# A change to a kernel

A Trainium2 kernel in Tile. Each change is traced through the code before it is run; then its result is given, and at the end why.

## The inputs

From the reference program:

~~~python
D_MODEL = 2048
BATCH = 1
SEQ = 256
DEPTH = 1
DEC_BATCH = 8
DEC_SEQ = 4
PAST_LEN = 2048
PAGE_SIZE = 128
EXPAND = 2
D_MIX = EXPAND * D_MODEL
D_RET = D_MIX // 2
D_RWKV = D_MIX - D_RET
RET_HEADS = 8
RET_HEAD_DIM = D_RET // RET_HEADS
RWKV_HEAD_DIM = 64
RWKV_HEADS = D_RWKV // RWKV_HEAD_DIM
DECAY_LORA = max(32, int(round(1.8 * math.sqrt(D_RWKV) / 32)) * 32)
A_LORA = DECAY_LORA
RET_CHUNK = 128
ROPE_THETA = 10000.0
NORM_EPS = 1e-6
GN_EPS = 1e-5
RWKV_GN_EPS = 64e-5
RET_Q = 0
RET_K = RET_Q + D_RET
RET_V = RET_K + D_RET
RET_G = RET_V + D_RET
RW_R = RET_G + D_RET
RW_K = RW_R + D_RWKV
RW_V = RW_K + D_RWKV
RW_G = RW_V + D_RWKV
RW_WD = RW_G + D_RWKV
RW_AD = RW_WD + DECAY_LORA
N_IN = RW_AD + A_LORA
N_SHIFT = 3 * D_RWKV + DECAY_LORA + A_LORA
kernel_name = 'hymba_retention_rwkv7_adaln_step'
_first_inputs = setup_inputs
_narrow_inputs = setup_inputs
~~~

The reference program's inputs, by name, type and shape:

~~~text
x_prompt: float32 [1, 256, 2048]
x_sample: float32 [8, 4, 2048]
c_prompt: float32 [1, 2048]
c_sample: float32 [8, 2048]
state_ret: float32 [1, 8, 8, 256, 256]
state_rwkv: float32 [1, 8, 32, 64, 64]
state_shift: float32 [1, 8, 2048]
norm_w: float32 [1, 2048]
w_ada: float32 [1, 2048, 6144]
b_ada: float32 [1, 6144]
w_in: float32 [1, 2048, 16576]
mu_shift: float32 [1, 6336]
w0_decay: float32 [1, 2048]
w2_decay: float32 [1, 96, 2048]
a0: float32 [1, 2048]
a2: float32 [1, 96, 2048]
k_k: float32 [1, 2048]
k_a: float32 [1, 2048]
r_k: float32 [1, 32, 64]
ln_x_w: float32 [1, 2048]
ln_x_b: float32 [1, 2048]
w_out: float32 [1, 4096, 2048]
final_norm_w: float32 [2048]
~~~

## The kernel

This version passes the check below. Parts that the changes do not touch are left out, as marked.

~~~python
import math
from contextlib import ExitStack
import numpy as np
import concourse.bass as bass
import concourse.tile as tile
from concourse import mybir
from concourse._compat import with_exitstack
F32 = mybir.dt.float32
F32R = mybir.dt.float32r
AF = mybir.ActivationFunctionType
ALU = mybir.AluOpType
AX = mybir.AxisListType
PSUM = bass.MemoryType.PSUM
P = 128
D = 2048
KT = D // P
TP = 256
NB = 8
TS = 4
NS = NB * TS
NR = TP + NS
# ... lines 22 to 24 left out
NH = NB + NR
# ... lines 26 to 31 left out
CH = 32
HB = CH // 2
NC = TP // CH
# ... lines 35 to 52 left out
    same = (s // TS) == (t // TS)
# ... lines 54 to 67 left out
    live = (p % 32) < 8
# ... lines 69 to 96 left out
):
# ... lines 98 to 100 left out
    MUL, ADD, SUB = ALU.mult, ALU.add, ALU.subtract
    ctx.enter_context(tc.manual_schedule())
    cp = ctx.enter_context(tc.tile_pool(name="cp", bufs=1))
    wp = ctx.enter_context(tc.tile_pool(name="wp", bufs=1))
# ... lines 105 to 108 left out
    mx = ctx.enter_context(tc.tile_pool(name="mx", bufs=1))
    rw_ctx = ctx.enter_context(ExitStack())
    rwp = rw_ctx.enter_context(tc.tile_pool(name="rw", bufs=1))
    hp_ctx = ctx.enter_context(ExitStack())
    hp_ = hp_ctx.enter_context(tc.tile_pool(name="hp", bufs=1, side="right"))
    def tps(name):
        return ptp.tile([P, 512], F32, tag="tp", name=name)
    def mm(out, lhsT, rhs, start=True, stop=True):
        T.matmul(out, lhsT, rhs, start=start, stop=stop)
    def tt(eng, out, in0, in1, op):
        eng.tensor_tensor(out=out, in0=in0, in1=in1, op=op)
    def stt(out, in0, scalar, in1, op0, op1):
        V.scalar_tensor_tensor(out=out, in0=in0, scalar=scalar, in1=in1, op0=op0, op1=op1)
# ... lines 122 to 132 left out
    hs2 = [slice(0, 64), slice(64, 128)]
    ha2 = [slice(0, 32), slice(64, 96)]
# ... lines 135 to 146 left out
    modS = rwp.tile([P, 32, 9], F32, tag="on", name="modS")
# ... lines 148 to 155 left out
    class Ctx:
        def __init__(self):
            self.done, self.urgent, self.dep = {}, False, 0.0
        def ready(self):
            return max(self.done.values(), default=0.0)
    clk = {"PE": 0.0, "DVE": 0.0, "ACT": 0.0, "POOL": 0.0, "DMA": 0.0}
    cur = [Ctx()]
    LAT = 0.2
    SAME = 0.12
    def account(eng, cost):
        c = cur[0]
        t = max([clk[eng], clk["PE"]] + [v if e != eng else v - LAT + c.dep for e, v in c.done.items() if eng != "PE"])
        clk[eng] = t + cost
        if eng == "PE":
            recent.append((t, cost * weight[0]))
# ... lines 171 to 196 left out
    def c_pool(name, a, k):
        n = free(k["out"] if "out" in k else a[0])
        if k.get("op") == ALU.pow:
            pow_end[0] = max(clk["POOL"], cur[0].ready()) + n * 0.182
# ... lines 201 to 210 left out
    V, S = Eng("DVE", nc.vector, c_dve), Eng("ACT", nc.scalar, c_act)
    G, T = Eng("POOL", nc.gpsimd, c_pool), Eng("PE", nc.tensor, c_pe)
    active, flags = [], {}
    pow_end = [0.0]
    IY = 1
    SP = 99
    SPC = 1.2
    BM = 0.8
    PM = 1.5
    def pool_free():
        return max(clk["POOL"], pow_end[0] + PM)
    LIM = {"DVE": 2, "ACT": 2}
# ... lines 223 to 229 stand in the diff
    def load_of_pe():
        since = clk["PE"] - WIN
# ... lines 232 to 238 stand in the diff
                break
            if max(item[1].ready(), item[2]) > now + EARLY:
# ... lines 241 to 252 stand in the diff
        while not all(n in flags for n in names):
            yield
        cur[0].done["flag"] = max(flags[n] for n in names)
        yield
    def pace(us=0.7):
        cur[0].done["DMA"] = clk["PE"] + us
        yield
    def dma(us):
        clk["DMA"] = max(clk["DMA"], clk["PE"]) + us
        return clk["DMA"] + 2.2
    def drain(*names):
        n0 = 0
        while not all(n in flags for n in names):
            tick(True)
            clk["PE"] += 0.2
            n0 += 1
            assert n0 < 20000, (names, [(i[0].__name__, i[0].gi_frame.f_lineno) for i in active], sorted(map(str, flags)))
    RAW, SPL, AHEAD, GR = 6, 4, 3, 3
    blocks = []
    PB = 0.3
    VC = 1.0
    HOL = 0
    SLK = 1
    ADA_TAGS = ("b4", "vkt", "s0b", "s0b", "AR", "BKt", "SC", "BK", "UV", "XR")
    class Block:
        def __init__(self, src, slots, after=None, before=None, is_split=True, width=512):
            self.src, self.slots, self.after = src, slots, ({} if after is None else after)
            self.before, self.is_split, self.width = before, is_split, width
            self.raw = self.hi = self.lo = None
            self.step, self.free, self.ticks, self.tag, self.at = 0, 1e9, 1, None, (0, 2)
        def load(self):
            if self.tag is None:
                self.raw = wp.tile([P, 512], F32, tag="raw", name="raw", bufs=RAW)
            else:
                self.raw = mx.tile([P, 1024], F32, tag=self.tag, name="raw", bufs=ADA_TAGS.count(self.tag))
            k = self.src.shape[0] // P
            load(out=self.raw[:, :self.width].rearrange("p (k c) -> p k c", k=k),
                 in_=self.src.rearrange("(k p) c -> p k c", p=P))
            self.there = dma(self.width * 1.43e-3)
        def prep(self, step, slack=False):
            self.step = step + 1
            if not self.is_split:
                return
            a = slice(0, self.width)
            old, cur[0] = cur[0], Ctx()
            if step == 0:
                self.hi = wp.tile([P, 512], F32R, tag="hi", name="whi", bufs=SPL)
                S.copy(self.hi[:, a], self.raw[:, a])
            else:
                self.lo = wp.tile([P, 512], F32R, tag="lo", name="wlo", bufs=SPL)
                pool = clk["DVE"] > clk["PE"] + VC and pool_free() < clk["PE"] + PB
                tt(G if pool else V, self.lo[:, a], self.raw[:, a], self.hi[:, a].bitcast(F32), SUB)
                self.free = cur[0].ready()
            cur[0] = old
    def wblocks(src, ncol, kgroups, widths, rhs, n, evacs, before=None, spare=None, kc=2, merge=True):
        accs = [None] * len(widths)
        out = []
        last = len(kgroups) - 1
        for ki, k0 in enumerate(kgroups):
            slots, after = [], {}
            blk = Block(src[k0 * P:(k0 + kc) * P], slots, after, before if ki == 0 else None, width=kc * ncol)
# ... lines 314 to 317 left out
            elif ki == 0 and merge:
                held, seq, blk.at = mine[1], mine[0], (0, 1)
            elif ki == 1 and merge:
                seq, blk.at = mine[0] + held + mine[1], (4, 5)
            else:
                seq, blk.at = mine[0] + mine[1], (0, 2)
            def slot(part, ki=ki):
                for b, k, j, k2, kind in part:
# ... lines 326 to 332 left out
                    mm(accs[j][:w, :n], (b.lo if kind == 2 else b.hi)[:, a], rl if kind == 1 else rh,
                       start=first, stop=(ki == last and k2 == kc - 1 and kind == 2))
            for i in range(0, len(seq), GR):
                slots.append(lambda part=seq[i:i + GR], slot=slot: slot(part))
            if ki == last:
                for j in range(len(widths)):
                    after[(3 * kc // GR) * (j + 1) - 1] = (lambda j=j: evacs(j, accs[j]))
            out.append(blk)
# ... lines 341 to 343 left out
    def feed(n):
        while loaded[0] < n:
            b = blocks[loaded[0]]
            q, lim = ring.setdefault(b.tag, []), RAW if b.tag is None else ADA_TAGS.count(b.tag)
            if len(q) >= lim and q[-lim].free > clk["PE"] + HOL:
                break
            q.append(b)
            b.load()
            loaded[0] += 1
    def go(final=False):
        i = go.pos
        n = len(blocks)
        while i < n:
# ... lines 357 to 360 left out
            while b.step < 2:
                b.prep(b.step)
            clk["PE"] = max(clk["PE"], b.there)
# ... lines 364 to 366 left out
            for s in range(m):
                b.slots[s]()
                if s in b.after:
                    old, cur[0] = cur[0], Ctx()
                    cur[0].done["PE"] = clk["PE"] + LAT
                    b.after[s]()
                    cur[0] = old
                t, left = i + 1, AHEAD
                while t < n and (not blocks[t].is_split or blocks[t].step == 2):
                    left -= blocks[t].is_split
                    t += 1
                if (t < n and blocks[t].raw is not None and (left > 1 or left == 1 and s in b.at) and
                        blocks[t].there < clk["PE"] + SOON):
                    blocks[t].prep(blocks[t].step, left <= SLK)
                if s == m - 1:
# ... lines 382 to 388 stand in the diff
    ada_done, ada_tag = [], [0]
    def ada_blocks(n):
        out, box = [], {}
        per = 4 if n < 16 else 2
        nb = KT // per
        for kb in range(nb):
            blk = Block(w_ada[0, kb * per * P:(kb + 1) * per * P, n * 256:(n + 1) * 256], [], {}, None, False,
                        per * 256)
            if n < 16:
                blk.tag = ADA_TAGS[ada_tag[0] % len(ADA_TAGS)]
                ada_tag[0] += 1
            def slot(kb=kb, blk=blk):
                k0 = per * kb
                if k0 == 0 or per == 2 and kb % 2 == 0:
                    box["ps"] = tps("adaps")
                ps = box["ps"]
                for k in range(k0, k0 + per):
                    mm(ps[32 * (k % 4):32 * (k % 4) + 32, 0:256], cT[:, 9 * k:9 * k + 32],
                       blk.raw[:, (k - k0) * 256:(k - k0 + 1) * 256],
                       start=(k < 4 or per == 2), stop=(k >= KT - 4 or per == 2))
                old, cur[0] = cur[0], Ctx()
                cur[0].done["PE"] = clk["PE"] + LAT
                if kb == (1 if per == 2 else nb - 1):
                    if ada_done:
                        drain(ada_done[-1])
                    ada_done.append(("ada", n))
                    box["sb"] = mx.tile([P, 256], F32, tag="adasb", name="adasb")
# ... lines 416 to 418 left out
                if kb == nb - 1:
                    spawn(fin(cur[0].ready()))
                cur[0] = old
            blk.slots.append(slot)
            blk.ticks = (kb % 2) if per == 2 else 4 if kb == nb - 1 else 0
            out.append(blk)
        def fin(t):
            cur[0].done["sb"] = t
            yield
            ps2 = tps("adat")
            for f in range(2):
                mm(ps2[:, 16 * f:16 * f + 9], box["sb"][:, f * P:(f + 1) * P], K("selada"))
            src = ps2[:, 0:32].rearrange("p (f i) -> p f i", f=2)[:, :, 0:9]
            bia = pt1[:, 2 * n:2 * n + 2].unsqueeze(2).to_broadcast([P, 2, 9])
            dst = modS[:, 2 * n:2 * n + 2, :] if n < 16 else modG[:, 2 * n - 32:2 * n - 30, :]
            if n // 8 == 1:
                stt(dst, src, 1.0, bia, ADD, ADD)
                nw = pt1[:, 48 + 2 * (n - 8):50 + 2 * (n - 8)].unsqueeze(2).to_broadcast([P, 2, 9])
                tt(V, dst, dst, nw, MUL)
            else:
                tt(V, dst, src, bia, ADD)
            flag(("ada", n))
        return out
    c9h = [mx.tile([9, 1024], F32, tag=t, name="c9") for t in ("AR", "BKt")]
# ... lines 443 to 449 left out
    pr1 = mx.tile([P, P], F32, tag="kf", name="pr1")
    pr2 = mx.tile([96, P], F32, tag="khi", name="pr2")
    xt = [yf[:, 0:D], yf[:, D:2 * D]]
    xs, ssr = yf[0:NS, 2 * D:3 * D], yf[0:NB, 3 * D:4 * D]
# ... lines 454 to 472 left out
        th = mx.tile([9, 1024], F32, tag="SC", name="th")
# ... lines 474 to 491 left out
            junk = mx.tile([P, 1024], F32, tag="BK" if hh else "UV", name="junk")
# ... lines 493 to 505 left out
    def hnorm(k):
        f = slice(k * P, (k + 1) * P)
        ps = tps("hps")
        T.transpose(ps[:, C_PR:C_PR + P], xt[0][:, f], idn)
        T.transpose(ps[:, C_PR + P:C_PR + 2 * P], xt[1][:, f], idn)
        T.transpose(ps[:, C_SM:C_SM + NS], xs[:, f], idn[0:NS, 0:NS])
        T.transpose(ps[:, 0:NB], ssr[:, f], idn[0:NB, 0:NB])
        hf = rwp.tile([P, NH], F32, tag="wc", name="hf", bufs=2)
        S.copy(hf[:, 0:NB], ps[:, 0:NB])
        ts(V, hf[:, C_PR:C_SM], ps[:, C_PR:C_SM], modS[:, 16 + k, 0:1], modS[:, k, 0:1], MUL, ADD)
        sv = bb(hf[:, C_SM:])
        tt(V, sv, bb(ps[:, C_SM:C_SM + NS]), modS[:, 16 + k, 1:9].unsqueeze(2).to_broadcast([P, NB, TS]), MUL)
        tt(V, sv, sv, modS[:, k, 1:9].unsqueeze(2).to_broadcast([P, NB, TS]), ADD)
        S.copy(Hhi[:, k, :], hf)
        tt(V, Hlo[:, k, :], hf, Hhi[:, k, :].bitcast(F32), SUB)
        G.tensor_copy(HS[:, k, 0:1], hf[:, C_SM - 1:C_SM])
        G.tensor_copy(HS[:, k, 1:9], sv[:, :, TS - 1])
    def h_gen(k):
        yield from wait(("ada", k // 2), ("ada", 8 + k // 2))
        hnorm(k)
        yield
        flag(("h", k))
    def mixed(acc, dst, w, mu, omu):
# ... lines 529 to 532 left out
        stt(dv[:, :, 0], acc[:w, 0:NB], mu, dv[:, :, 0], MUL, ADD)
    def w_tile(name, tag="wc"):
        return rwp.tile([P, NH], F32, tag=tag, name=name, bufs=2)[:, 0:NR]
# ... lines 536 to 543 left out
    def in_group(c0, shift, evacs, before=None, ncol=256, widths=(P, P), spare=None, merge=True):
        return wblocks(w_in[0, :, c0:c0 + ncol], ncol, KG, widths, shift_rhs if shift else plain_rhs,
                       NH if shift else NR, evacs, before, spare, merge=merge)
    def lora_evac(j, acc):
# ... lines 548 to 551 left out
        else:
            flag("lora")
    eps_ = []
    for i in range(2):
        ep = rwp.tile([P, NC, 33], F32, name=f"ep{i}")
        es = rwp.tile([P, NB, 5], F32, name=f"es{i}")
        V.memset(ep[:, :, 0:1], 1.0)
        V.memset(es[:, :, 0:1], 1.0)
        eps_.append((ep, es))
    keep = rwp.tile([P, NR], F32, name="keep")
    V.memset(keep, 1.0)
    V.memset(keep[:, 0:TP:CH], 0.0)
    V.memset(keep[:, TP:NR:TS], 0.0)
    def shift_gen():
        for g in range(4):
            ps = tps("shp")
            for i in range(4):
                T.transpose(ps[0:9, i * P:(i + 1) * P], HS[:, 4 * g + i, :], idn)
            so = mx.tile([9, 512], F32, tag="b4", name="sho")
            S.copy(so, ps[0:9, :])
            yield
            store(out=shift_p[0, :, g * 512:(g + 1) * 512], in_=so[0:1, :])
            store(out=shift_s[0, :, g * 512:(g + 1) * 512], in_=so[1:9, :])
            yield
    def rwkv_blocks(q):
        f0 = 256 * q
        PT = [2 * q, 2 * q + 1]
        B = {"q": q}
        col = lambda a, b: (lambda p: a[:, b + PT[p]:b + PT[p] + 1])
# ... lines 581 to 585 left out
        def before():
            if q > 0:
                drain(("bk", q - 1))
            B["w2"] = w2 = rwp.tile([LORA, 2, 256], F32, tag="w2", name="w2")
            load(out=w2[:, 0, :], in_=w2_decay[0, :, f0:f0 + 256])
            load(out=w2[:, 1, :], in_=a2[0, :, f0:f0 + 256])
            B["w2t"] = clk["PE"] + 6.0
            B["em"] = rwp.tile([P, 2, NR], F32, tag="em", name="em")
            B["ta"] = rwp.tile([P, 2, NR], F32, tag="ta", name="ta")
            B["dec"] = [rwp.tile([P, 16], F32, tag=f"dec{p}", name="dec", bufs=2) for p in range(2)]
            spawn(lora_gen(), 4)
            spawn(main_gen())
        def load_state():
            spawn(state_gen())
        def state_gen():
            if q > 0:
                yield from wait(("out", q - 1, 0), ("out", q - 1, 1))
            B["s0r"] = []
            for p in range(2):
                s0r = rwp.tile([P, NB, 2, 32], F32, tag=f"s0r{p}", name="s0r")
                for h in range(2):
                    for kh in range(2):
                        for vh in range(2):
                            load(out=s0r[64 * h + 32 * kh:64 * h + 32 * kh + 32, :, vh, :],
# ... lines 610 to 612 left out
                            yield from pace()
                B["s0r"].append(s0r)
            cur[0].done["DMA"] = t
            yield
            flag(("s0r", q))
        def evac(what):
            def f(j, acc):
                if what == "g":
                    silu2(sg[:, j, :], acc[:, :NR])
                else:
                    i = "rkv".index(what)
                    if what != "r" and j == 0:
                        if q > 0:
                            drain(("bps", q - 1))
                        B[what + "w"] = rwp.tile([P, 2, NR], F32, tag=what + "w", name=what + "w")
# ... lines 628 to 630 left out
                if j == 1:
                    flag((what, q))
            return f
        def lora_gen():
# ... lines 635 to 637 left out
            yield from wait("lora")
            if q > 0:
                yield from wait(("bps", q - 1))
# ... lines 641 to 652 left out
            for p in range(2):
# ... lines 654 to 662 left out
                V.tensor_copy(B["dec"][p][:, 0:8], ep[:, :, 32])
                V.tensor_copy(B["dec"][p][:, 8:16], es[:, :, 4])
            flag(("la", q))
        def main_gen():
            em, ta = B["em"], B["ta"]
            yield from wait(("k", q))
            kw = B["kw"]
            yield
            if q == 0:
                yield from shift_gen()
            sqs = []
            for p in range(2):
                sq = w_tile("sq", "wa")
                act(sq, kw[:, p], AF.Square, scale=kkc(p))
                sqs.append(sq)
            yield
            yield from head_sum(sqs, lambda p: sqs[p], True)
# ... lines 680 to 683 left out
            yield from wait(("la", q))
            if q > 0:
                yield from wait(("ops", q - 1))
            AR = mx.tile([P, 2, 9, 2, CH], F32, tag="AR", name="AR")
            for p in range(2):
                ep, es = eps_[p]
                stt(AR[:, p, 0:8, 0, :], c9(kkn[p][:, 0:TP]), -1.0, ep[:, :, 0:32], MUL, MUL)
                stt(bb(AR[:, p, 8, 0, :]), bb(kkn[p][:, TP:NR]), -1.0, es[:, :, 0:4], MUL, MUL)
                yield
            kps = []
            for p in range(2):
# ... lines 695 to 697 left out
                kps.append(kp)
                yield
                tt(V, kp, kp, kw[:, p], MUL)
            yield from wait(("r", q))
            for p in range(2):
                ep, es = eps_[p]
                tt(V, AR[:, p, 0:8, 1, :], c9(r[:, p, 0:TP]), ep[:, :, 1:33], MUL)
                tt(V, bb(AR[:, p, 8, 1, :]), bb(r[:, p, TP:NR]), es[:, :, 1:5], MUL)
                yield
            BK = mx.tile([P, 2, 9, 2, CH], F32, tag="BK", name="BK")
            for p in range(2):
                stt(BK[:, p, :, 0, :], c9(ta[:, p]), 0.5, c9(em[:, p]), MUL, MUL)
                tt(V, BK[:, p, :, 1, :], c9(kps[p]), c9(em[:, p]), MUL)
                yield
                stt(kps[p], r[:, p], rkc(p), kps[p], MUL, MUL)
            flag(("bk", q))
            BKt = mx.tile([P, 2, 9, 64], F32, tag="BKt", name="BKt")
            SC = mx.tile([P, 2, 9, 64], F32, tag="SC", name="SC")
            UV = mx.tile([P, 2, 9, 64], F32, tag="UV", name="UV")
            B.update(AR=AR, BKt=BKt, SC=SC, UV=UV)
# ... lines 718 to 723 stand in the diff
                        for h in hs2:
                            mm(scp[h, 64 * (c - c0):64 * (c - c0) + 64], flat(BK[h, p, c]), flat(AR[h, p, c]))
                    n = c1 - c0
                    tt(V, SC[:, p, c0:c1, :], scp[:, 0:64 * n].rearrange("p (c t) -> p c t", t=64),
                       mk[:, m0:m0 + 64].unsqueeze(1).to_broadcast([P, n, 64]), MUL)
                yield from pace(SPC)
            B["zt"] = mx.tile([P, 1056], F32, tag="b4", name="zt")
            spawn(inv_gen(), 1)
            spawn(turn_gen(BK, BKt))
            yield from wait(("v", q))
            spawn(bonus_gen(kps))
            vw = B["vw"]
            for p in range(2):
                V.transpose(UV[:, p, :, 32:64], c9(vw[:, p, :]))
                yield
                for h in range(2):
                    S.copy(UV[quad(h, 1), p, :, 0:32], UV[quad(h, 0), p, :, 32:64])
                yield
            if q > 0:
                yield from wait(("xr", q - 1))
# ... lines 744 to 749 stand in the diff
                        for h in hs2:
                            v = slice(h.start + 32, h.stop)
                            mm(avp[h, 64 * (c - c0):64 * (c - c0) + 64], SC[v, p, c, :], UV[v, p, c, :])
                    act(XR[:, p, c0:c1, :].rearrange("p c k -> p (c k)"), avp[:, 0:64 * (c1 - c0)], AF.Copy,
# ... lines 754 to 762 stand in the diff
            hsh = rwp.tile([P, 2, 9], F32, tag="hsh", name="hsh")
            for p in range(2):
                tq = rwp.tile([P, NR], F32, tag="tq", name="tq")
                V.transpose(tq, src[p])
                V.tensor_reduce(out=hsum[:, p], in_=c9(tq), axis=AX.X, op=ADD)
            for b in range(4):
                V.tensor_copy(hsh[32 * b:32 * b + 32], hsum[32 * (b ^ 1):32 * (b ^ 1) + 32])
            tt(V, hsum, hsum, hsh, ADD)
            if norm:
                ts(V, hsum, hsum, 1e-24, None, ALU.max)
                yield
                tt(G, hsum, hsum, nhalf[:, 0:18].rearrange("p (a c) -> p a c", a=2), ALU.pow)
            yield
            for p in range(2):
                V.transpose(dst(p), hsum[:, p].unsqueeze(2).to_broadcast([P, 9, CH]))
        def bonus_gen(kps):
            vw = B["vw"]
            yield from head_sum(kps, lambda p: yd(p))
# ... lines 781 to 783 left out
            flag(("bps", q))
        def turn_gen(BK, BKt):
            for a in range(2):
                V.transpose(BKt[:, :, :, 32 * a:32 * a + 32], BK[:, :, :, a, :])
                yield
            for h in range(2):
                low, high = BKt[quad(h, 0), :, :, 32:64], BKt[quad(h, 1), :, :, 0:32]
                sw = B["zt"][96:128, 0:576].rearrange("t (p c k) -> t p c k", p=2, c=9)
# ... lines 792 to 795 left out
            flag(("bkt", q))
        def inv_gen():
            SC = B["SC"]
            cur[0].urgent = False
            zt = B["zt"]
            z = zt[0:32, 0:1024].rearrange("s (t b) -> s t b", b=32)
            xt_ = zt[64:96, 0:1024].rearrange("s (t b) -> s t b", b=32)
            xr_ = zt[0:32, 0:512].rearrange("t (s b) -> t s b", b=32)
            xbf = zt[32:64, 0:1024]
            x3 = xbf.rearrange("b (t s) -> b t s", s=CH)
            diag = zt[32:64].rearrange("b (a r) -> b a r", a=2)[:, :, 0:512].rearrange(
                "b a (t s) -> b a t s", s=CH)[:, :, :, 0:HB]
            itmp = rwp.tile([P, 256], F32, tag="itmp", name="itmp")
            for h in range(2):
                for p in range(2):
                    o = (2 * h + p) * 8
                    S.copy(z[:, :, o:o + 8].rearrange("s t c -> s c t"), SC[64 * h:64 * h + 32, p, 0:8, 0:CH])
# ... lines 813 to 815 left out
            G.memset(x3[:, HB:, 0:HB], 0.0)
            yield
            cur[0].dep = SAME
            for j in range(1, HB - 1):
# ... lines 820 to 822 left out
                tt(V, tv, diag[:, :, j + 1:, j:j + 1].to_broadcast(shape), diag[:, :, j:j + 1, 0:j].to_broadcast(shape), MUL)
# ... lines 824 to 826 left out
            cur[0].dep = 0.0
            V.transpose(xr_.rearrange("t s b -> t (s b)"), x3[:, :, 0:HB].rearrange("b t s -> b s t"))
            V.transpose(xt_.rearrange("s t b -> s (t b)"), xbf)
            B["WT"] = WT = rwp.tile([P, 2, NC, CH], F32, tag="WT", name="WT")
            MR = rwp.tile([P, 2 * NC, HB], F32, tag="MR", name="MR")
            wv = WT.rearrange("s p c t -> s (p c) t")
            yield
            for h in range(2):
# ... lines 835 to 848 stand in the diff
                    mm(ps[a.start:a.start + HB, HB * i:HB * i + HB], itmp[a, HB * i:HB * i + HB], wv[a, i, HB:])
            for a in ha2:
                a = slice(a.start, a.start + HB)
                V.tensor_copy(wv[a, :, HB:], ps[a, 0:256].rearrange("s (i t) -> s i t", t=HB))
            yield
            flag(("inv", q))
        def chain_gen():
            AR, BKt, UV, XR, WT, dec = B["AR"], B["BKt"], B["UV"], B["XR"], B["WT"], B["dec"]
# ... lines 857 to 875 stand in the diff
                    sn = rwp.tile([P, 64], F32, tag=f"S{p}", name=f"S{p}", bufs=2)
                    d = dec[p][:, c:c + 1]
                    if c == 0:
                        ts(V, sn, chs[p][:, 128:192], d, None, MUL)
                    else:
                        stt(sn, chs[p][:, 128:192], d, SP[p], MUL, ADD)
                    St[p] = sn
                    if c < NC - 1:
# ... lines 884 to 890 stand in the diff
                V.transpose(so, St[p])
                sos.append(so)
            spawn(so_gen(sos), 3)
            cur[0].urgent = False
        def so_gen(sos):
            for p in range(2):
                for h in range(2):
                    for kh in range(2):
# ... lines 899 to 902 left out
                        yield from pace()
        def state_out(p, s0r):
            for h in range(2):
                for kh in range(2):
                    for vh in range(2):
                        store(out=rwkv_s[0, :, 2 * PT[p] + h, 32 * vh:32 * vh + 32,
                                         32 * kh:32 * kh + 32].rearrange("b v k -> v b k"),
                              in_=s0r[64 * h + 32 * kh:64 * h + 32 * kh + 32, :, vh, :])
# ... lines 911 to 963 stand in the diff
                        for h in hs2:
                            mm(ops[h, 64 * (c - c0):64 * (c - c0) + 64], SC[h, p, c, :], UV[h, p, c, :])
                    xv = XR[:, p, c0:c1, :].rearrange("p c k -> p (c k)")
                    tt(V, xv, ops[:, 0:64 * (c1 - c0)], xv, ADD)
                yield from pace(SPC)
            flag(("ops", q))
            for p in range(2):
                for c in range(9):
                    V.bn_stats(bst[:, 9 * p + c], XR[:, p, c, :])
                yield
            mean, dif, var = gst[:, 0], gst[:, 1], gst[:, 2]
            tt(V, mean, bst[:, :, 1], bst[:, :, 4], ADD)
            tt(V, dif, bst[:, :, 1], bst[:, :, 4], SUB)
            tt(V, var, bst[:, :, 2], bst[:, :, 5], ADD)
# ... lines 978 to 981 left out
            ts(G, var, var, 1.0 / 64, 64e-5, MUL, ADD)
            tt(G, var, var, nhalf[:, 0:18], ALU.pow)
            yield
            for p in range(2):
                tt(V, XR[:, p], XR[:, p], gst[:, 0, 9 * p:9 * p + 9].unsqueeze(2).to_broadcast([P, 9, 64]), SUB)
                yield
            for p in range(2):
                o = XR[:, p]
                tt(V, o, o, gst[:, 2, 9 * p:9 * p + 9].unsqueeze(2).to_broadcast([P, 9, 64]), MUL)
                on = rwp.tile([P, NR], F32, tag="on", name="on")
# ... lines 992 to 997 left out
                if p == 1:
                    flag(("xr", q))
# ... lines 1000 to 1002 left out
            flag(("rw", q))
# ... lines 1004 to 1008 left out
    def rtile(shape, tag, bufs=1, dt=F32):
        return mx.tile(shape, dt, tag=tag, name=tag, bufs=bufs)
    qpt = rtile([P, 2, NB, 32], "qp")
# ... lines 1012 to 1014 left out
    def ret_blocks(h):
        f0 = 256 * h
        B = {}
# ... lines 1018 to 1053 left out
        def mix():
            dj, kdc, eps = K("dj"), K("kd"), K("eps")
            djs, kds, hl = K("djs"), K("kds"), K("hl")
            if h > 0:
                yield from wait(("ret", h - 1))
# ... lines 1059 to 1061 left out
                S0[i] = rtile([P, 2, 2, 256], "s0b", 2)
# ... lines 1063 to 1071 left out
            yield from wait(("rv", h))
# ... lines 1073 to 1099 left out
            vkt = rtile([P, 2, 2, 256], "vkt")
# ... lines 1101 to 1124 left out
            def norm1(*ii):
# ... lines 1126 to 1130 left out
                tt(G, rs[:, a, 0], mv[:, a, 1], eps[:, 3 * h + ii[0]:3 * h + ii[0] + n], ADD)
                tt(G, rs[:, a, 0], rs[:, a, 0], nhalf[:, 0:n], ALU.pow)
                for i in ii:
                    ts(G, rs[:, i, 1:2], mv[:, i, 0:1], rs[:, i, 0:1], -1.0, MUL, MUL)
# ... lines 1135 to 1137 left out
            for i in range(2):
                ps = tps("rop")
                if i == 0:
                    mm(ps[:, 0:256], sc[:, 0:P], vt[:, 0])
                else:
                    mm(ps[:, 0:256], sc[:, P:256], vt[:, 0], start=True, stop=False)
                    mm(ps[:, 0:256], sd, vt[:, 1], start=False, stop=True)
                S.copy(on[i], ps[:, 0:256])
                yield
            yield from norm1(0, 1)
            so = rtile([P, 2, 256], "vT")
            for dt in range(2):
                ps = tps("rst")
                for jt in range(2):
                    mm(ps[:, 0:256], kt[:, jt, dt * P:(dt + 1) * P], vt[:, jt], start=(jt == 0), stop=(jt == 1))
                S.copy(so[:, dt], ps[:, 0:256])
# ... lines 1154 to 1156 left out
            cur[0].urgent = False
# ... lines 1158 to 1164 left out
            store(out=ret_p[0, 0, h].rearrange("(dt d) e -> d dt e", d=P), in_=so)
            flag(("reto", h))
# ... lines 1167 to 1169 left out
                t = kf if b2 == 0 else rtile([P, 256], "khi")
                act(t, vf, AF.Copy, scale=hl[:, 2 + 2 * b2:3 + 2 * b2])
                yield
                stt(v4[:, b2], vhi.bitcast(F32), hl[:, 3 + 2 * b2:4 + 2 * b2], t, MUL, ADD)
            yield
            gs = [slice(32 * g, 32 * g + 32) for g in range(4)]
            for r in range(2):
# ... lines 1177 to 1183 stand in the diff
                        mm(cps[gs[g], 0:256], qpt[:, dt, 2 * g + r], S0[2 * r + g // 2][:, g % 2, dt],
                           start=(dt == 0), stop=(r == 1 and dt == 1))
                if r == 0:
                    for g in range(4):
                        mm(cps[gs[g], 0:256], sct[:, g], vf, start=False, stop=True)
                    S.copy(on[2], cps[:, 0:256])
                else:
                    tt(V, on[2], cps[:, 0:256], on[2], ADD)
                for x in range(2):
                    s0 = S0[2 * r + x]
                    ups = [tps("ups") for gi in range(2)]
                    for dt in range(2):
                        for gi in range(2):
                            mm(ups[gi][:, 256 * dt:256 * dt + 256], k4[gs[2 * x + gi], dt * P:(dt + 1) * P],
# ... lines 1198 to 1204 stand in the diff
                    if r == 0:
                        spawn(next_s0(2 + x, t))
                    if r == 1 and x == 0:
                        yield from norm1(2)
            norm2(2)
            flag(("rcn", h))
            yield
            yield from wait(("rg", h), ("rw", h))
            sg = B["g"]
            for et in range(2):
                ps = tps("ryt")
# ... lines 1216 to 1223 left out
            flag(("ret", h))
# ... lines 1225 to 1228 left out
    for g in range(8):
# ... lines 1230 to 1233 left out
        for k in (2 * g, 2 * g + 1):
            spawn(h_gen(k))
        old = lora[g].before
        lora[g].before = (lambda old=old, g=g: (drain(("h", 2 * g), ("h", 2 * g + 1)), old() if old else None))
# ... lines 1238 to 1243 left out
    def with_gate(unit, every=10):
        for i, b in enumerate(unit):
            blocks.append(b)
# ... lines 1247 to 1251 left out
    O = {}
    def split_pair(i, pool=False):
        k0 = korder[i]
        hi, lo = O[i]
        S.copy(hi, y[:, k0:k0 + 2])
        yield
        tt(G if pool else V, lo, y[:, k0:k0 + 2], hi.bitcast(F32), SUB)
        yield
        flag(("ys", k0))
    def first_split():
        yield from wait(("bkt", 7))
        pair = mx.tile([P, 2, 2, NR], F32R, tag="BK", name="ypair")
        O[0] = (pair[:, 0], pair[:, 1])
        yield from split_pair(0)
# ... lines 1266 to 1276 left out
    def out_pool(first, n):
        p2 = ctx.enter_context(tc.tile_pool(name=f"p2{first}", bufs=1, side="right" if first == 1 else "left",
                                            reuse_waits="tile"))
        for i in range(first, first + n):
            O[i] = tuple(p2.tile([P, 2, NR], F32R, name=f"y{part}{i}") for part in ("hi", "lo"))
    def out_before():
        hp_ctx.close()
        out_pool(1, 8)
        spawn(split_gen())
        tick()
    def split_gen():
        cur[0].urgent = True
        for i in range(1, 16):
            if i == 9:
                yield from wait(("rw", 7))
                rw_ctx.close()
                out_pool(9, 7)
            if korder[i] == 14:
                yield from wait(("ret", 7))
            yield from split_pair(i, i % SP == SP - 1)
# ... lines 1297 to 1299 left out
        load(out=fw, in_=final_norm_w.rearrange("(a d) -> a d", a=1).to_broadcast([P, D]))
        flag("xv")
    xv = [yf[:, 0:D], yf[:, D:2 * D], yf[0:NS, 2 * D:3 * D]]
    fw = yf[:, 3 * D:4 * D]
    sst = mx.tile([P, 3, KT], F32, tag="adasb", name="sst")
    G.memset(sst, 0.0)
    def out_evac(o0):
        def f(j, acc):
            o = o0 + j
            drain(("ada", 16 + o // 2))
            yt = mx.tile([P, NR], F32, tag=f"rot{o % 2}", name="yt")
            act(yt[:, 0:TP], acc[:, 0:TP], AF.Copy, scale=modG[:, o, 0:1])
            tt(V, bb(yt[:, TP:NR]), bb(acc[:, TP:NR]),
               modG[:, o, 1:9].unsqueeze(2).to_broadcast([P, NB, TS]), MUL)
            spawn(out_gen2(o, yt), 3)
        return f
    def out_gen2(o, yt):
        f = slice(o * P, (o + 1) * P)
        yield from wait("xv")
        ps = tps("otp")
# ... lines 1320 to 1322 left out
        jk = mx.tile([P, 3, P], F32, tag="vT" if o % 2 else "sgr", name="jk")
# ... lines 1324 to 1331 left out
        flag(("o", o))
    place = {k0 + d: (i, d) for i, k0 in enumerate(korder) for d in range(2)}
    y_rhs = lambda k: tuple(part[:, place[k][1], :] for part in O[place[k][0]])
    def out_group(o0, n, kg, kc, before=None):
        return wblocks(w_out[0, :, o0 * P:(o0 + n) * P], n * P, kg, (P,) * n, y_rhs, NR, out_evac(o0), before, kc=kc)
    ob = out_group(0, 2, korder, 2, out_before)
    for b, k0 in zip(ob, korder):
        old = b.before
# ... lines 1340 to 1349 stand in the diff
    blocks.extend(out_group(3, 1, kfour, 4))
    for o0 in range(4, KT, 2):
        blocks.extend(out_group(o0, 2, korder, 2))
    go(final=True)
    drain(*[("o", o) for o in range(KT)])
    rr = mx.tile([P, 3], F32, name="rr")
    V.tensor_reduce(out=rr, in_=sst, op=ALU.add, axis=AX.X)
    ts(G, rr, rr, 1.0 / D, 1e-6, MUL, ADD)
    tt(G, rr, rr, nhalf[:, 0:3], ALU.pow)
# ... lines 1359 to 1373 left out
def kernel(**inputs):
    import concourse.bacc as _bacc
    from concourse.bass_utils import run_bass_kernel_spmd as _run
# ... lines 1377 to 1379 left out
    for name, a in named:
        arrays[f"in_{name}_dram"] = a
        args.append(nc.dram_tensor(f"in_{name}_dram", a.shape, mybir.dt.from_np(a.dtype), kind="ExternalInput").ap())
    for i, (shape, dtype) in enumerate(_OUTS):
        dt = mybir.dt.from_np(np.dtype(dtype))
        args.append(nc.dram_tensor(f"out_{i}_dram", shape, dt, kind="ExternalOutput").ap())
# ... lines 1386 to 1389 left out
~~~

## The check

Each version is built for the chip and then run in the instruction-level simulator with its race detector on. The run must end, and the outputs must be finite and agree with the reference within bounds. A version can fail by a data race, a semaphore race, a deadlock, NaN or inf, wrong values, a read of memory that it has not written, or a refusal by the build. The simulator fills memory that was never written with NaN and refuses most reads of bytes that still belong to an earlier tile. Tile gives a tile its slot at its first write; tiles of one tag take their slots in the order in which the code first writes them, while other ready work may be reordered; a deadlock over slots is found when the kernel is built. The race detector takes semaphore waits and drains, with what follows from them, as order. Queue order serves between TensorE's matmuls and transposes, except in the row-tile case below; on another engine it does not order a compute instruction's write after an earlier compute instruction's read, whatever the distance. It also counts as data races, when nothing orders them, two engines on one PSUM bank and 32-partition quadrant, reads included; two matmuls from different row tiles of one tiling mode into one bank and quadrant; and two Pool instructions in which different Q7 cores both read or both write the same 16 partitions, the cores being counted from each operand's start partition. A wait on an engine's compute instruction covers its earlier compute instructions. Most reads of SBUF or PSUM bytes last written under another tensor's name are refused, padding included.

## Change 1, to the kernel above

~~~diff
--- before.py
+++ after.py
@@ -223,7 +223,7 @@
     EARLY = 0.4
     SOON = 1.5
     def spawn(gen, delay=0):
-        active.append([gen, Ctx(), clk["PE"] + 0.7 * delay])
+        active.append([gen, Ctx(), clk["PE"] + 0.7 * delay, None, None])
     THR = 0
     WIN = 3.4
     recent = []
@@ -232,7 +232,10 @@
         while recent and recent[0][0] < since:
             recent.pop(0)
         return sum(c for _, c in recent) / WIN
-    def tick(all_=False):
+    PART, CHAIN = "part", "chain"
+    HOLD = 0.8
+    def tick(all_=False, parted=False):
+        held = []
         for item in sorted(active, key=lambda i: not i[1].urgent):
             now = clk["PE"]
             if not all_ and load_of_pe() < THR:
@@ -241,12 +244,23 @@
                 continue
             if not item[1].urgent and any(clk[e] > now + LIM[e] for e in LIM):
                 continue
-            old, cur[0] = cur[0], item[1]
-            try:
-                next(item[0])
-            except StopIteration:
-                active.remove(item)
-            cur[0] = old
+            if item[3] is not None:
+                if item[4] is None:
+                    item[4] = now
+                held.append(item)
+            else:
+                step(item)
+        if all_ or parted or len(held) > 1 or any(item[3] == CHAIN or clk["PE"] - item[4] >= HOLD for item in held):
+            for item in held:
+                step(item)
+    def step(item):
+        old, cur[0] = cur[0], item[1]
+        item[4] = None
+        try:
+            item[3] = next(item[0])
+        except StopIteration:
+            active.remove(item)
+        cur[0] = old
     def flag(name):
         flags[name] = cur[0].ready()
     def wait(*names):
@@ -382,7 +396,7 @@
                     b.free = min(b.free, clk["PE"] + LAT)
                 feed(n)
                 for _ in range(b.ticks):
-                    tick()
+                    tick(parted=not b.is_split)
             i += 1
         go.pos = i
     go.pos = 0
@@ -718,6 +732,7 @@
             mk = K("mwkv")
             flat = lambda t: t.rearrange("p a t -> p (a t)")
             for p in range(2):
+                yield PART
                 for c0, c1, m0 in ((0, 8, 0), (8, 9, 64)):
                     scp = tps("scp")
                     for c in range(c0, c1):
@@ -744,6 +759,7 @@
             XR = mx.tile([P, 2, 9, 64], F32, tag="XR", name="XR")
             B["XR"] = XR
             for p in range(2):
+                yield PART
                 for c0, c1 in ((0, 8), (8, 9)):
                     avp = tps("avp")
                     for c in range(c0, c1):
@@ -754,9 +770,12 @@
                         scale=K("amask"))
                 yield from pace(SPC)
             yield from wait(("inv", q), ("bkt", q))
-            spawn(sample_gen(), 2)
+            B["s0"] = mx.tile([P, 2, NB, 64], F32, tag="b4", name="s0")
+            B["xs"] = rwp.tile([P, 2, 64], F32, tag="MR", name="xs")
+            for p in range(2):
+                spawn(sample_gen(p), 2 + p)
             yield from chain_gen()
-            yield from wait(("smp", q), ("bps", q))
+            yield from wait(("smp", q, 0), ("smp", q, 1), ("bps", q))
             yield from out_gen()
         def head_sum(src, dst, norm=False):
             hsum = rwp.tile([P, 2, 9], F32, tag="hsum", name="hsum")
@@ -835,14 +854,14 @@
                 S.copy(MR[ha2[h]], xr_[:, :, 16 * h:16 * h + 16].rearrange("t s b -> t b s"))
             for h in range(2):
                 S.copy(wv[ha2[h]], xt_[:, :, 16 * h:16 * h + 16].rearrange("s t b -> s b t"))
-            yield
+            yield PART
             ps = tps("iva")
             for i in range(2 * NC):
                 for a in ha2:
                     mm(ps[a, HB * i:HB * i + HB], SC[a, i // NC, i % NC, 0:CH], MR[a, i, :])
             S.copy(itmp[0:32], ps[0:32, 0:256])
             V.tensor_copy(itmp[64:96], ps[64:96, 0:256])
-            yield
+            yield PART
             ps = tps("ivb")
             for i in range(2 * NC):
                 for a in ha2:
@@ -857,19 +876,20 @@
             St, SP = [None, None], [None, None]
             cur[0].urgent = False
             chs = [pch.tile([P, 512], F32, tag="ch", name="ch") for p in range(2)]
+            yield PART
             for c in range(NC):
                 if c > 0:
                     for p in range(2):
                         for h in hs2:
                             mm(chs[p][h, 0:64], AR[h, p, c].rearrange("p a t -> p (a t)"), St[p][h, :])
                         tt(V, XR[:, p, c, :], chs[p][:, 0:64], XR[:, p, c, :], ADD)
-                    yield
+                    yield CHAIN
                 for p in range(2):
                     for a in ha2:
                         mm(chs[p][a, 64:128], WT[a, p, c, :], XR[a, p, c, :])
                     S.copy(UV[0:32, p, c, :], chs[p][0:32, 64:128])
                     V.tensor_copy(UV[64:96, p, c, :], chs[p][64:96, 64:128])
-                yield
+                yield CHAIN
                 for p in range(2):
                     for h in hs2:
                         mm(chs[p][h, 128:192], BKt[h, p, c, :], UV[h, p, c, :])
@@ -884,7 +904,7 @@
                         sp = rwp.tile([P, 64], F32, tag=f"SP{p}", name=f"SP{p}")
                         ts(V, sp, sn, dec[p][:, c + 1:c + 2], None, MUL)
                         SP[p] = sp
-                yield
+                yield CHAIN
             sos = []
             for p in range(2):
                 so = rwp.tile([P, 64], F32, tag=f"SP{p}", name="so")
@@ -911,53 +931,51 @@
                         dma(0.19)
                         yield from pace()
             flag(("out", q, p))
-        def sample_gen():
+        def sample_gen(p):
             AR, BKt, SC, UV, XR, dec = B["AR"], B["BKt"], B["SC"], B["UV"], B["XR"], B["dec"]
-            yield from wait(("s0r", q))
+            yield from wait(("s0r", q), ("bkt", q))
             bm = K("bmask").unsqueeze(2).to_broadcast([P, NB, 64])
             fl = lambda t: t.rearrange("p b v -> p (b v)")
-            for p in range(2):
-                s0r = B["s0r"][p]
-                s0u = mx.tile([P, 2, NB, 64], F32, tag="b4", name="s0u")
-                s0, uvm = s0u[:, 0], s0u[:, 1]
-                V.transpose(fl(s0), s0r.rearrange("p b v k -> p (b v k)"))
-                yield
-                xps = tps("xps")
-                for h in hs2:
-                    mm(xps[h], AR[h, p, 8].rearrange("p a t -> p (a t)"), fl(s0)[h])
-                tt(V, uvm, xps.rearrange("p (b v) -> p b v", b=NB), bm, MUL)
-                xs_ = rwp.tile([P, 64], F32, tag="bst", name="xs")
-                V.tensor_reduce(out=xs_, in_=uvm.rearrange("p b v -> p v b"), axis=AX.X, op=ADD)
-                tt(V, XR[:, p, 8, :], XR[:, p, 8, :], xs_, ADD)
-                tt(V, s0, s0, dec[p][:, 8:16].unsqueeze(2).to_broadcast([P, NB, 64]), MUL)
-                yield
-                for it in range(3):
-                    ups = tps("ups")
-                    src = XR if it == 0 else UV
-                    for a in ha2:
-                        mm(ups[a, 0:64], SC[a, p, 8, 0:CH], src[a, p, 8, :])
-                    for a in ha2:
-                        tt(V, UV[a, p, 8, :], ups[a, 0:64], XR[a, p, 8, :], ADD)
-                    yield
-                tt(G, uvm, UV[:, p, 8, :].unsqueeze(1).to_broadcast([P, NB, 64]), bm, MUL)
-                yield
-                sps = tps("sps")
-                for h in hs2:
-                    mm(sps[h], BKt[h, p, 8, :], fl(uvm)[h])
-                tt(V, uvm, sps.rearrange("p (b v) -> p b v", b=NB),
-                   dec[p][:, 8:16].unsqueeze(2).to_broadcast([P, NB, 64]), MUL)
-                yield
-                tt(V, fl(s0), fl(s0), fl(uvm), ADD)
-                yield
-                V.transpose(s0r.rearrange("p b v k -> p (b v k)"), fl(s0))
-                yield
-                spawn(state_out(p, s0r))
-            flag(("smp", q))
+            s0r = B["s0r"][p]
+            s0, xs_, uvm = B["s0"][:, p], B["xs"][:, p], s0r.rearrange("p b v k -> p b (v k)")
+            V.transpose(fl(s0), s0r.rearrange("p b v k -> p (b v k)"))
+            yield PART
+            xps = tps("xps")
+            for h in hs2:
+                mm(xps[h], AR[h, p, 8].rearrange("p a t -> p (a t)"), fl(s0)[h])
+            tt(V, uvm, xps.rearrange("p (b v) -> p b v", b=NB), bm, MUL)
+            V.tensor_reduce(out=xs_, in_=uvm.rearrange("p b v -> p v b"), axis=AX.X, op=ADD)
+            tt(V, XR[:, p, 8, :], XR[:, p, 8, :], xs_, ADD)
+            tt(V, s0, s0, dec[p][:, 8:16].unsqueeze(2).to_broadcast([P, NB, 64]), MUL)
+            yield PART
+            for it in range(3):
+                ups = tps("ups")
+                src = XR if it == 0 else UV
+                for a in ha2:
+                    mm(ups[a, 0:64], SC[a, p, 8, 0:CH], src[a, p, 8, :])
+                for a in ha2:
+                    tt(V, UV[a, p, 8, :], ups[a, 0:64], XR[a, p, 8, :], ADD)
+                yield PART if it < 2 else None
+            tt(G, uvm, UV[:, p, 8, :].unsqueeze(1).to_broadcast([P, NB, 64]), bm, MUL)
+            yield PART
+            sps = tps("sps")
+            for h in hs2:
+                mm(sps[h], BKt[h, p, 8, :], fl(uvm)[h])
+            tt(V, uvm, sps.rearrange("p (b v) -> p b v", b=NB),
+               dec[p][:, 8:16].unsqueeze(2).to_broadcast([P, NB, 64]), MUL)
+            yield
+            tt(V, fl(s0), fl(s0), fl(uvm), ADD)
+            yield
+            V.transpose(s0r.rearrange("p b v k -> p (b v k)"), fl(s0))
+            yield
+            spawn(state_out(p, s0r))
+            flag(("smp", q, p))
         def out_gen():
             SC, UV, XR = B["SC"], B["UV"], B["XR"]
             bst = rwp.tile([P, 18, 6], F32, tag="bst", name="bst")
             gst = rwp.tile([P, 3, 18], F32, tag="gst", name="gst")
             for p in range(2):
+                yield PART
                 for c0, c1 in ((0, 8), (8, 9)):
                     ops = tps("ops")
                     for c in range(c0, c1):
@@ -1177,7 +1195,7 @@
                 while 2 * r + 1 not in there:
                     yield
                 cur[0].done["DMA"] = max(there[2 * r], there[2 * r + 1])
-                yield
+                yield PART
                 cps = tps("rcr")
                 for dt in range(2):
                     for g in range(4):
@@ -1198,7 +1216,7 @@
                                v4[gs[2 * x + gi], r])
                     for gi in range(2):
                         stt(s0[:, gi], s0[:, gi], GAM[h] ** TS, ups[gi].rearrange("p (d e) -> p d e", d=2), MUL, ADD)
-                    yield
+                    yield PART if x == 0 else None
                     for gi in range(2):
                         store(out=ret_s[0, 4 * x + 2 * gi + r, h].rearrange("(dt d) e -> d dt e", d=P), in_=s0[:, gi])
                     t = dma(1.46)
@@ -1340,10 +1358,9 @@
         b.before = (lambda old=old, k0=k0: (old() if old else None, drain(("ys", k0))))
     kfour = korder[::2]
     oc = out_group(2, 1, kfour, 4)
-    nl = 1
     late = [b for n in range(NT, 24) for b in ada_blocks(n)]
     per = 2
-    for b in ob[:16 - nl] + oc[:7] + ob[16 - nl:] + oc[7:]:
+    for b in [x for i in range(7) for x in (ob[2 * i], ob[2 * i + 1], oc[i])] + ob[14:] + oc[7:]:
         blocks.extend([b] + late[:per])
         del late[:per]
     blocks.extend(late)
~~~

### Trace

1. Hunks in order.
 - `spawn` items grow to five fields.
 - `tick` parks items whose last yield was non-None and releases them together; `step` is new.
 - `go` passes `parted=not b.is_split`.
 - `yield PART` goes before the scp and avp parts of `main_gen`.
 - `B["s0"]` is [P,2,8,64] in mx tag `b4`; `B["xs"]` is [P,2,64] in rwp tag `MR`. Two `sample_gen(p)` are spawned, with flags `("smp", q, p)`.
 - `inv_gen`, `chain_gen`, `out_gen` and the retention `mix` have marked yields.
 - `sample_gen` places `uvm` inside `s0r`.
 - The order of `ob` and `oc` blocks changes; `nl` goes.

2. Can a parked item be lost or crash? A plain `yield` and those in `wait` and `pace` give None, so `item[3]` is None and the item steps at once. `yield PART` sets "part". On the next eligible tick `item[4]` becomes `now`, and `clk["PE"] - item[4]` is a float difference. Every item in `held` has `item[4]` set, so the `any` never subtracts None. A lone `PART` item is released after 0.8 us of PE clock, if not before. The iteration runs over a sorted copy, so `active.remove` is safe. `drain` reads only `i[0]`, so the longer list is harmless.

3. Can `drain` spin on a parked item? It calls `tick(True)`, and `if all_ or parted ...` releases all held items. It adds 0.2 to the PE clock each turn. This closes.

4. Does a new yield cut through a live PSUM tile? In `main_gen` and `out_gen` the yield comes before `tps(...)`. In `inv_gen`, "iva" is fully read by `S.copy(itmp[0:32]...)` and `V.tensor_copy(itmp[64:96]...)` before `yield PART`. In `chain_gen`, `chs` comes from its own pool `pch` and is unwritten at the new yield. In `mix`, `yield PART` stands before `cps = tps("rcr")`, and the later one follows the `stt` reads of both `ups`. No "tp" tile gains a longer life.
 The conditional `yield PART if it < 2 else None` parses as the yield of the conditional.

5. Tag `b4`: who else uses it near `s0`? `zt` of q is read by `inv_gen` and `turn_gen`; `B["s0"]` is created after `wait(("inv", q), ("bkt", q))`, and both flags come after the last zt uses printed. The next `zt` belongs to q+1: its `main_gen` first waits on `("ops", q)`. That flag is set in `out_gen(q)`, after `wait(("smp", q, 0), ("smp", q, 1), ("bps", q))`. Each smp flag follows the last read of `s0`, the final `V.transpose`. The tile is 2*8*64*4 = 4096 bytes against zt's 4224, so the slot does not grow. `sho` in `shift_gen` comes before zt in the same `main_gen`.

6. Is each half of `s0` written before it is read? p=0: `V.transpose(fl(s0), ...)` writes all 512 elements of half 0 on 128 partitions; p=1 likewise for half 1. The matmul reads `fl(s0)[h]` of its own half only. No read of NaN or of a foreign tile name follows.

7. Tag `MR` for `xs`: MR has the explicit tag `tag="MR"`, and `xs` passes the same. The two live tiles `ep0` and `ep1`, in a bufs=1 pool with one variable name, show that without tag= the name supplies their tag. MR is 16*16*4 = 1024 bytes; xs is 2*64*4 = 512. MR's last read is the "iva" matmul, before the `inv` flag. xs is last read by `tt(V, XR[:, p, 8, :], ..., xs_, ADD)`, before its smp flag, and the next MR is written only after `("ops", q)`. `tensor_reduce` writes each 64-element half before that read. Were the tag separate, it would cost 512 bytes.

8. `uvm` inside `s0r`: does it destroy state? Trip p=0:
 - transpose reads s0r into s0;
 - `tt(V, uvm, xps...)` overwrites s0r;
 - reduce reads it;
 - G writes the masked UV into it;
 - the "sps" matmul reads it;
 - V writes sps times the decay into it;
 - `tt(V, fl(s0), fl(s0), fl(uvm), ADD)` reads it;
 - the last transpose writes s0r whole from s0.
 The original state is already in s0 when it is overwritten, and all accesses go through one tile, so its access history carries RAW, WAR and WAW on V, G and PE. `p b v k -> p b (v k)` is [P,8,64] contiguous, so `fl` gives 512. The store in `state_out` is spawned after the last transpose. The next `s0r` load waits on both `("out", q-1, p)`. This closes.

9. Engine legality: G has operands `uvm`, `UV` and `bm`, all SBUF; PSUM operands xps and sps go to V only, one per instruction. `xps[h]` is 512 fp32, one bank. Row tiles 0 and 64 write output partitions 0-63 and 64-127, which are different quadrants, so the row-tile collision named in the Trainium skill's PSUM page does not arise.

10. Two samplers and the chain interleaved: is anything shared? The chain uses c = 0..7 of XR, UV, AR and BKt. Samplers use index 8 with their own p. First trip: `ups` reads XR[a,p,8] and V writes UV[a,p,8]; trips 2 and 3 read UV[a,p,8]. UV[:,p,8] rows 32:64 and 96:128 hold v, and are untouched. `BKt` index 8 is covered by `("bkt", q)`. Numbers equal the earlier serial form. `bst` is now used only by `out_gen`.

11. A waiter on the old `("smp", q)` would hang; every printed wait on it is changed. Whether an omitted line names it is not visible.

12. Block order by hand: i=0 gives ob0, ob1, oc0; i=3 gives ob6, ob7, oc3; i=6 gives ob12, ob13, oc6; then ob14, ob15, oc7. That is 16 + 8 = 24 blocks, each once. Accumulators: two of ob and one of oc are open together, three, the same peak as when oc[:7] ran with ob15 pending.

13. Does oc[i] read y before it exists? It needs k = korder[2i]..+3. `b.before` of ob[2i] and ob[2i+1] drains `("ys", korder[2i])` and `("ys", korder[2i+1])`. If korder[2i+1] = korder[2i]+2, all four are ready. korder is left out; `kfour = korder[::2]` with kc=4 covers 32 k tiles only if the even entries are the multiples of 4, and the natural pairing is adjacent. O[9], needed by oc4, is made in `split_gen` before `("ys", korder[9])`, which ob9 drains.

14. `held`: does a deferred matmul span a wider gap? ob1 uses ob0's hi and lo, and they remain neighbours. For oc with one width, `after[(3 * kc // GR) * (j + 1) - 1]` is 11//3 = 3, from (12//3)*1-1, so its 12 matmuls belong to j=0 and there is no j=1 part to hold. The first branch of that test is left out. hi and lo are then used in block order against SPL = 4.

15. Tail: ob15 then oc7 were already neighbours, so `rot0` for o=0 and then o=2 keeps its distance. As to `rw_ctx.close()` and `state_out`: parallel samplers spawn it no later in step count, and `out_gen` gains two parked yields.

16. Weighing: no printed line gives a fault. The riskiest new access is `uvm` over `s0r`, closed by the opening transpose into `s0` and by the final transpose writing s0r whole. Remaining risk sits in the modelled emission timing, the hidden korder and the slot reuse that depends on them. The forecast is a pass.

Verdict before the run: it passes the check (chance of passing: 84 in 100).

### Result

The version passed the check. It also gave the right result on a Trainium2 chip.

## Why change 1 passed

A near version deadlocked:

~~~text
DeadlockException: Deadlock detected!
Tile s0u_2326 (needed by I-2327, InstStreamTranspose from kernel.py::209) is waiting for a slot of tag 'b4' of pool 'mx' (bufs=2); all of that tag's slots are held by s0u_2324, zt_2018.
Tile raw_2434 (needed by I-2435, InstDMACopy from kernel.py::289) is waiting for a slot of tag 'raw' (without tag= or offset=, a tile's tag is its name) of pool 'wp' (bufs=5); all of that tag's slots are held by raw_2341, raw_2346, raw_2348, raw_2350, raw_2367.
Tile whi_2439 (needed by I-2440, InstTensorCopy from kernel.py::209) is waiting for a slot of tag 'hi' of pool 'wp' (bufs=4); all of that tag's slots are held by whi_2322, whi_2372, whi_2392, whi_2414.
[cut]
~~~

From that version to this one (the hunks that bear on the fault; 21 others are left out):

~~~diff
--- before.py
+++ after.py
@@ -728,5 +743,5 @@
                        mk[:, m0:m0 + 64].unsqueeze(1).to_broadcast([P, n, 64]), MUL)
                 yield from pace(SPC)
-            B["zt"] = mx.tile([P, 1056], F32, tag="b4", name="zt", bufs=2)
+            B["zt"] = mx.tile([P, 1056], F32, tag="b4", name="zt")
             spawn(inv_gen(), 1)
             spawn(turn_gen(BK, BKt))
@@ -754,7 +770,9 @@
                         scale=K("amask"))
                 yield from pace(SPC)
-            for p in range(2):
-                spawn(sample_gen(p), p)
             yield from wait(("inv", q), ("bkt", q))
+            B["s0"] = mx.tile([P, 2, NB, 64], F32, tag="b4", name="s0")
+            B["xs"] = rwp.tile([P, 2, 64], F32, tag="MR", name="xs")
+            for p in range(2):
+                spawn(sample_gen(p), 2 + p)
             yield from chain_gen()
             yield from wait(("smp", q, 0), ("smp", q, 1), ("bps", q))
@@ -919,17 +938,15 @@
             fl = lambda t: t.rearrange("p b v -> p (b v)")
             s0r = B["s0r"][p]
-            s0u = mx.tile([P, 2, NB, 64], F32, tag="b4", name="s0u", bufs=2)
-            s0, uvm = s0u[:, 0], s0u[:, 1]
+            s0, xs_, uvm = B["s0"][:, p], B["xs"][:, p], s0r.rearrange("p b v k -> p b (v k)")
             V.transpose(fl(s0), s0r.rearrange("p b v k -> p (b v k)"))
-            yield
+            yield PART
             xps = tps("xps")
             for h in hs2:
                 mm(xps[h], AR[h, p, 8].rearrange("p a t -> p (a t)"), fl(s0)[h])
             tt(V, uvm, xps.rearrange("p (b v) -> p b v", b=NB), bm, MUL)
-            xs_ = rwp.tile([P, 64], F32, tag="bst", name="xs")
             V.tensor_reduce(out=xs_, in_=uvm.rearrange("p b v -> p v b"), axis=AX.X, op=ADD)
             tt(V, XR[:, p, 8, :], XR[:, p, 8, :], xs_, ADD)
             tt(V, s0, s0, dec[p][:, 8:16].unsqueeze(2).to_broadcast([P, NB, 64]), MUL)
-            yield
+            yield PART
             for it in range(3):
                 ups = tps("ups")
~~~

The change could most easily have broken in the single slot of tag `b4`, shared by `zt` and the new `B["s0"]`. Two lines keep it right. `yield from wait(("inv", q), ("bkt", q))` stands before both the creation of `s0` and `spawn(sample_gen(p), 2 + p)`, so every printed use of `zt` is emitted before the first write of `s0`. One `mx.tile([P, 2, NB, 64], F32, tag="b4", name="s0")` then holds both halves, so the two samplers never compete for a slot.

The near version spawned the samplers before that wait and gave each its own `s0u`, with bufs=2. `sample_gen` waits for `("bkt", q)` but not for `("inv", q)`, so `inv_gen` could still have uses of `zt` to emit. The message shows this: `s0u_2326`, needed by the transpose I-2327, waits while `s0u_2324` and `zt_2018` hold both slots. Three tiles wanted two slots. The uses that would free `zt` or the first `s0u` likely stood behind that transpose in Vector order. The waiting `raw` and `hi` tiles are likely consequences.

The mask product moved into `s0r`. That is safe because the first transpose has copied the state to `s0`, and the last rewrites `s0r` whole before `spawn(state_out(p, s0r))`. The slot rule comes from the message and the stated behaviour of Tile.

The trace in hindsight. The forecast was right. Step 5 decided it: both flags precede `s0`, and the next `zt` waits for `("ops", q)`, behind both `smp` flags. Step 8 closed the other real risk, `uvm` over `s0r`. Step 13 rested on the unprinted `korder` ("the natural pairing is adjacent"), and step 11 left open a waiter in unprinted lines. Step 15's "no later in step count" was a guess. The pass settles the first two for this build; of step 15 it shows only that nothing broke, not the step count. Step 7's reading of `ep0` and `ep1` is confirmed by the message, which says that a tile without tag= or offset= takes its name as tag.

To carry over. When a serial generator is split into two that interleave, count the tiles of each tag that can be live at once, and check that every last use of the slot's earlier holder is emitted before the new tile's first write. Wait on each generator that uses the earlier holder, not only on one of them.
